# Two-layer transformer with two attention kinds and a squared-ReLU MLP

A Trainium2 kernel in raw Bass, and a series of changes to it. Each change is traced through the code, then its result is given.

SP loads float32 weight packs into the two slots of `raw`. ScalarE rounds each pack into the high part of one of four slots of `w`, and GpSimd, or the Vector engine for the first packs, subtracts to form the low part; `w_hi` and `w_ready` count the two steps. TensorE forms three products per chunk of a pack into PSUM, and the Vector engine scales sums and adds those of the output and down projections into the residual `x`, which is held as eight chunks of 128 rows. `tile_done` and `d_drained` return weight slots and PSUM banks. At the end of the last layer the final two chunks are computed in halves of 256 columns, the final norm's statistics are formed per half, and chunk pairs of `x` are scaled, then stored by SP and ScalarE.

## The inputs

The reference program's inputs, by name, type and shape:

~~~text
x: float32 [1, 512, 1024]
positions: int32 [512]
attn_norm: float32 [2, 1024]
w_in: float32 [2, 1024, 2304]
sb_norm: float32 [2, 512]
swa_norm: float32 [2, 512]
sinks: float32 [2, 8]
w_out: float32 [2, 1024, 1024]
mlp_norm: float32 [2, 1024]
w_up: float32 [2, 1024, 4096]
w_down: float32 [2, 4096, 1024]
final_norm: float32 [1024]
~~~

## The kernel

This version passes the check below. Parts that the changes do not touch are left out, as marked.

~~~python
from contextlib import ExitStack
import numpy as np
import concourse.bass as bass
from concourse import mybir
F32 = mybir.dt.float32
F32R = mybir.dt.float32r
I32 = mybir.dt.int32
ALU = mybir.AluOpType
ACT = mybir.ActivationFunctionType
AX = mybir.AxisListType
P = 128
DM = 1024
T = 512
DEPTH = 2
DH = 64
SB_HEADS, SWA_HEADS, KV_HEADS = 8, 8, 2
SB_W, SWA_W = SB_HEADS * DH, SWA_HEADS * DH
PAIRS = SB_HEADS // 2
D_FF = 4 * DM
EPS = 1e-6
NEG = -1e30
THETA = 10000.0
KC = DM // P
NB = T // P
SCALE = DH ** -0.5
IN_TILES = 18
OUT_PACKS = KC // 2
QUARTERS = 4
SWA_OUT, SB_OUT = IN_TILES, IN_TILES + OUT_PACKS
MLP_AT = IN_TILES + 2 * OUT_PACKS
PACKS = MLP_AT + QUARTERS * 2 * KC
SPLIT_SLOTS = 4
RAW_SLOTS = 2
AHEAD = SPLIT_SLOTS - 1
GAINS = KC + KC + KC
SWA_TILE = IN_TILES
SB_TILE = SWA_TILE + KC
MLP_TILE = SB_TILE + KC
CLOSING = (KC - 2, KC - 1)
VECTOR_SCALES, GPSIMD_SCALES = [[0, 2], list(range(0, KC, 2))], [4, 6]
STORES = [[(0, c) for c in range(0, KC, 2)] + [(1, 0), (1, 4)], [(1, 2), (1, 6)]]
HALF = T // 2
DENSE = MLP_TILE + QUARTERS * 2 * KC
TILES_0 = [
    ("sbk", 0), ("sbq", 0), ("swq", 0), ("swq", 1), ("sbv", 0), ("swk", 0), ("swv", 0), ("sbq", 1),
    ("sbk", 1), ("swq", 2), ("swq", 3), ("sbv", 1), ("sbk", 2), ("sbq", 2), ("sbk", 3), ("sbv", 2),
    ("sbq", 3), ("sbv", 3),
]
TILES_1 = [
    ("sbq", 0), ("swq", 0), ("swk", 0), ("swq", 1), ("sbv", 0), ("sbk", 0), ("swv", 0), ("sbq", 1),
    ("sbk", 1), ("swq", 2), ("swq", 3), ("sbk", 2), ("sbv", 1), ("sbq", 2), ("sbk", 3), ("sbv", 2),
    ("sbv", 3), ("sbq", 3),
]
COLUMN_BLOCK = {"sbq": 0, "sbk": 4, "sbv": 8, "swq": 12, "swk": 16, "swv": 17}
Z_AT = {0: 0, 1: 512, 3: 896, 2: 1024}
Z_LEN = {j: T - P * j for j in range(NB)}
Z_ALL = sum(Z_LEN.values())
LAST_HEAD = SB_HEADS - 1
PIECE_BLOCKS = ((1, 2, 3), (0,))
PIECE_SUMS = [sorted(((j, jj) for j in blocks for jj in range(j, NB)), key=lambda pair: pair[1]) for blocks in PIECE_BLOCKS]
PIECE_LAST = (2, 0)
PIECE_COLUMNS = (slice(Z_AT[1], Z_ALL), slice(0, Z_AT[1]))
PIECES = 2 * SB_HEADS
# ... lines 64 to 106 left out
    def __init__(self, tiles, order):
        self.tiles = tiles
        self.tile_of = {kind: t for t, kind in enumerate(tiles)}
        self.steps = [(word.rstrip("0123456789"), int(word.lstrip("ABCDEFGHKLMNOPQRSTUVWX")))
                      for word in order.split()]
        self.w_use = self.numbered("WS", "WT", "NA", "NW", "NS")
        self.w_norm = {"attention": self.w_use["NA", 0], "swa": self.w_use["NW", 0], "sb": self.w_use["NS", 0],
                       "mlp": len(self.w_use)}
        self.o_use = self.numbered("BA", "WA")
        self.th_use, self.tl_use, self.vl_use = self.numbered("TH"), self.numbered("TL"), self.numbered("VL")
        self.vt_use, self.re_use = self.numbered("VT"), self.numbered("RE")
        self.scaled = self.numbered("TE", "RA")
    def numbered(self, *kinds):
        return {s: n for n, s in enumerate(x for x in self.steps if x[0] in kinds)}
PLANS = [Plan(TILES_0, ORDER_0), Plan(TILES_1, ORDER_1)]
W_USES = len(PLANS[0].w_use) + 1
O_USES = len(PLANS[0].o_use)
QK_TILES, V_TILES = len(PLANS[0].th_use), len(PLANS[0].vl_use)
ROPE_TILES = len(PLANS[0].re_use)
SCALES = len(PLANS[0].scaled)
SWA_STEPS = SWA_HEADS // 4 * NB
SWA_CHUNKS = SWA_HEADS // 2
NORMS = {"attention": 0, "swa": 1, "sb": 2, "mlp": 3}
assert all(p.w_norm["attention"] < p.w_norm["swa"] < p.w_norm["sb"] for p in PLANS)
CREDIT = SPLIT_SLOTS
SPLIT_AT = {0: (MLP_AT - 1, MLP_AT), 2: (MLP_AT + 1,), 4: (MLP_AT + 2,)}
ADDS = KC - 1
START, PASSES = 0, 2 * DEPTH
FULL_AT = [0] + [KC + ADDS * k for k in range(PASSES)]
ADDED_AT = [0, 0]
for k in range(1, PASSES):
    ADDED_AT.append(ADDED_AT[-1] + (ADDS if k % 2 else ADDS - 1))
TWO_PI = 2 * np.pi
ROUND = 1.5 * 2.0 ** 23
PI_BELOW = 3.1415925
def pieces(value, bits, n):
    out = []
    for _ in range(n):
        unit = 2.0 ** (np.floor(np.log2(abs(value))) - bits + 1)
        out.append(float(np.round(value / unit) * unit))
        value -= out[-1]
    return out
TWO_PI_PARTS = pieces(TWO_PI, 12, 3)
def slot_of(p):
    return p % SPLIT_SLOTS
def last_tile(p):
    if p < 0:
        return p
    if p < IN_TILES:
        return p
    if p < MLP_AT:
        return SWA_TILE + 2 * (p - SWA_OUT) + 1
    return MLP_TILE + p - MLP_AT
def free_after(p):
    return last_tile(p - SPLIT_SLOTS)
def build(nc, x_in, positions, weights, gains_in, sinks_in, inv_freq_in, out):
    with ExitStack() as ctx:
        def sb(name, shape, dtype=F32):
            return ctx.enter_context(nc.sbuf_tensor(name, shape, dtype))
        def sem(name):
            return ctx.enter_context(nc.semaphore(name))
        Z3 = ctx.enter_context(nc.psum_tensor("Z", [P, 3, T], F32))
        O = ctx.enter_context(nc.psum_tensor("O", [P, T], F32))
        DW = ctx.enter_context(nc.psum_tensor("DW", [P, 4, T], F32))
        D, W = DW[:, 0:2, :], DW[:, 2:4, :]
        z_main = Z3[:, :, :].rearrange("p a b -> p (a b)")[:, 0:Z_ALL]
        z_last = DW[:, 1:4, :].rearrange("p a b -> p (a b)")[:, 0:Z_ALL]
        Z = [z_last if n == LAST_HEAD else z_main for n in range(SB_HEADS)]
# ... lines 175 to 230 left out
        def v_part(kind, j, f):
            heads = vsw[:, :, :, :] if kind == "swv" else vst[:, j % 2]
            return heads.rearrange("p j a d -> p (j a) d")[:, :, f * DH:(f + 1) * DH]
        def qk_part(kind, j, f):
            return {"swq": qsw[:, j % 2, f]}[kind]
        def head(a):
            return slice(a * DH, (a + 1) * DH)
        def gain_of(l, i):
            return gains[:, l * GAINS + i:l * GAINS + i + 1]
        work0, work1 = work[:, 0, 0:T], work[:, 0, T:2 * T]
# ... lines 241 to 244 left out
        first_half = [slice(0, KC // 2), slice(KC // 2, KC)]
        columns = [slice(h * HALF, (h + 1) * HALF) for h in range(2)]
        closing_bank = [[D[:, (MLP_TILE + KC + d + 1) % 2, 0:HALF] for d in CLOSING],
                        [Z3[:, i, 0:HALF] for i in range(2)]]
        raw_in = [sem(f"raw_in{i}") for i in range(RAW_SLOTS)]
        x_loaded = [sem(f"x_loaded{c}") for c in range(KC)]
        positions_loaded, sinks_loaded, gains_loaded, out_stored = map(sem, (
            "positions_loaded", "sinks_loaded", "gains_loaded", "out_stored"))
        raw_half, w_half_hi, w_half, gained = map(sem, ("raw_half", "w_half_hi", "w_half", "gained"))
        tile_done, half_done, vt_done, w_full, z_full, zx_full, o_full = map(sem, (
            "tile_done", "half_done", "vt_done", "w_full", "z_full", "zx_full", "o_full"))
        (w_hi, kf_hi, v_hi, sb_ln, sb_hi, z_drained, sb_ahi, swa_exp, pt_hi, o_moved, n_ln, n_exp, mw_hi, mb_hi, x_hi,
         sq_full, mlp_relu, mlp_hi, trig, kf_moved, swa_sq) = map(sem, (
             "w_hi", "kf_hi", "v_hi", "sb_ln", "sb_hi", "z_drained", "sb_ahi", "swa_exp", "pt_hi", "o_moved",
             "n_ln", "n_exp", "mw_hi", "mb_hi", "x_hi", "sq_full", "mlp_relu", "mlp_hi", "trig", "kf_moved", "swa_sq"))
        (d_drained, scaled, qk_ready, v_ready, w_drained, sb_sp, sb_split, swa_max, swa_rcp, pt_ready,
         o_drained, swa_o, sb_o, mw_norm, mw_ready, mb_ready, x_full, xa_ready, xm_ready, mlp_sq, u_ready, angle,
         start_summed, y_vector, closing_rms) = map(sem, (
             "d_drained", "scaled", "qk_ready", "v_ready", "w_drained", "sb_sp", "sb_split",
             "swa_max", "swa_rcp", "pt_ready", "o_drained", "swa_o", "sb_o", "mw_norm", "mw_ready", "mb_ready",
             "x_full", "xa_ready", "xm_ready", "mlp_sq", "u_ready", "angle",
             "start_summed", "y_vector", "closing_rms"))
        (w_ready, sb_alo, masks, sq_added, start_added, swa_p, swa_summed, turned_sin, y_gpsimd) = map(sem, (
            "w_ready", "sb_alo", "masks", "sq_added", "start_added", "swa_p", "swa_summed", "turned_sin", "y_gpsimd"))
        x_dram = x_in.rearrange("(c p) t -> p c t", p=P)
        out_dram = out.rearrange("(c p) t -> p c t", p=P)
        block = ctx.enter_context(nc.Block())
        rms_o = [O[:, columns[h]] for h in range(2)]
        def both_by_rms(h, c, rms):
            both = x[:, c:c + 2, columns[h]]
            return both, both, rms.unsqueeze(1).to_broadcast([P, 2, HALF]), ALU.mult
        def gains_applied(h, c):
            return KC + 2 * h if c in CLOSING else KC - len(CLOSING)
        def wait_scaled(engine, h, c):
            if c in VECTOR_SCALES[h]:
                engine.wait_ge(y_vector, h * len(VECTOR_SCALES[0]) + VECTOR_SCALES[h].index(c) + 1)
            else:
                engine.wait_ge(y_gpsimd, GPSIMD_SCALES.index(c) + 1)
        @block.sync
        def _(sp_):
            sp_.dma_start(raw[:, 0, first_half[0]], weights[0][:, 0:KC // 2 * P]).then_inc(raw_half, 16)
            sp_.dma_start(x[:, 1], x_dram[:, 1]).then_inc(x_loaded[1], 16)
            sp_.dma_start(raw[:, 0, first_half[1]], weights[0][:, KC // 2 * P:]).then_inc(raw_in[0], 16)
            for c in range(3, KC):
                sp_.dma_start(x[:, c], x_dram[:, c]).then_inc(x_loaded[c], 16)
            sp_.dma_start(raw[:, 1], weights[1]).then_inc(raw_in[1], 16)
            sp_.dma_start(posi, positions.partition_broadcast(P)).then_inc(positions_loaded, 16)
            sp_.dma_start(inv_freq[:, :], inv_freq_in).then_inc(positions_loaded, 16)
            sp_.dma_start(sinks[:, :], sinks_in.partition_broadcast(P)).then_inc(sinks_loaded, 16)
            def load(at, n):
                sp_.wait_ge(w_ready, at + n + 1)
                sp_.dma_start(raw[:, n % RAW_SLOTS], weights[bass.ds(at + n + RAW_SLOTS, 1)].rearrange(
                    "a p k -> p (a k)")).then_inc(raw_in[n % RAW_SLOTS], 16)
            for n in range(AHEAD):
                sp_.wait_ge(w_ready, n + 1)
                sp_.dma_start(raw[:, n % RAW_SLOTS], weights[n + RAW_SLOTS]).then_inc(raw_in[n % RAW_SLOTS], 16)
            for l, plan in enumerate(PLANS):
                for step, n in plan.steps:
                    if step == "CL":
                        load(l * PACKS, n)
                last = l == DEPTH - 1
                with sp_.Fori(MLP_AT // 2 - 1, PACKS // 2 - 2 if last else (PACKS + AHEAD - 1) // 2) as i:
                    for n in (1, 2):
                        load(l * PACKS + i * RAW_SLOTS, n)
                if last:
                    load(l * PACKS, PACKS - AHEAD)
            for n in range(RAW_SLOTS):
                sp_.wait_ge(raw_in[n], PACKS // 2 * DEPTH * 16)
            for h, c in STORES[0]:
                wait_scaled(sp_, h, c)
                sp_.dma_start(out_dram[:, c:c + 2, columns[h]], x[:, c:c + 2, columns[h]]).then_inc(out_stored, 16)
            sp_.wait_ge(out_stored, 16 * KC)
        @block.tensor
        def _(pe):
            def products(slot, bank, rhs, chunks, at0, first, last, ready=None):
                for i, c in enumerate(chunks):
                    if ready is not None:
                        ready(c)
                    k, start, stop = at0 + i, first and i == 0, last and i == len(chunks) - 1
                    pe.matmul(bank, w[:, slot, 0, k], rhs[:, 0, c], start=start, stop=False)
                    pe.matmul(bank, w[:, slot, 0, k], rhs[:, 1, c], start=False, stop=False)
                    mm = pe.matmul(bank, w[:, slot, 1, k], rhs[:, 0, c], start=False, stop=stop)
                return mm
            def take(l, p, tile, q=0):
                pe.wait_ge(w_ready, l * PACKS + q * 2 * KC + p + 1)
                pe.wait_ge(d_drained, l * DENSE + q * 2 * KC + tile + 1)
            def add_norm(squares, start, stop):
                return pe.matmul(W[:, 0, :], minus_one[:, :].bitcast(F32), squares, start=start, stop=stop)
            def norm_sum(k):
                pe.wait_ge(sq_added, ADDED_AT[k] + ADDS - 1)
                add_norm(acc[:, 0, :], True, False)
                pe.wait_ge(sq_full, FULL_AT[k] + ADDS)
                add_norm(sq[1], False, True).then_inc(w_full, 1)
            pe.sem_inc(tile_done, CREDIT)
            for l, plan in enumerate(PLANS):
                for step, n in plan.steps:
                    if step == "T":
                        def ready(i):
                            pe.wait_ge(xa_ready, l * KC + i + 1)
                        if l == 0 and n == 0:
                            pe.wait_ge(w_half, 1)
                        else:
                            pe.wait_ge(w_ready, l * PACKS + n + 1)
                        if n < 2 or n > 5:
                            pe.wait_ge(d_drained, l * DENSE + n + 1)
# ... lines 350 to 352 left out
                    elif step == "U":
                        def ready(i):
                            pe.wait_ge(xa_ready, l * KC + i + 1)
                        if l == 0 and n == 0:
                            pe.wait_ge(w_ready, 1)
                        products(slot_of(l * PACKS + n), tile_bank[n], xa, range(KC // 2, KC), KC // 2, False, True,
                                 ready if n == 0 else None).then_inc(tile_done, 1)
                    elif step == "NP":
                        pe.wait_ge(masks, 5)
                        pe.wait_ge(w_drained, 1)
                        pe.wait_ge(start_added, 1)
# ... lines 364 to 366 left out
                    elif step == "NA":
                        if l == 0:
                            pe.wait_ge(start_summed, 2)
                            add_norm(sq_start[4], False, True).then_inc(w_full, 1)
                        else:
                            pe.wait_ge(w_drained, l * W_USES + plan.w_norm["attention"] + 1)
                            norm_sum(2 * l)
                    elif step == "NW":
                        pe.wait_ge(swa_summed, l * SWA_STEPS + SWA_STEPS)
                        pe.wait_ge(w_drained, l * W_USES + plan.w_norm["swa"] + 1)
                        add_norm(acc[:, 0, :], True, True).then_inc(w_full, 1)
# ... lines 378 to 489 left out
                    def ready(i):
                        pe.wait_ge(mb_ready, l * PAIRS + i + 1)
# ... lines 492 to 499 left out
                        def ready(i):
                            pe.wait_ge(xm_ready, l * KC + i + 1)
# ... lines 502 to 510 left out
                        def ready(i):
                            pe.wait_ge(u_ready, l * QUARTERS * KC + q * KC + i + 1)
# ... lines 513 to 524 left out
            def closing_products(h, i):
                p = MLP_AT + KC + CLOSING[i]
                slot = slot_of((DEPTH - 1) * PACKS + p)
                if h == 0:
                    take(DEPTH - 1, p, MLP_TILE + KC + CLOSING[i], QUARTERS - 1)
                for k in range(KC):
                    for a, b in ((0, 0), (0, 1), (1, 0)):
                        mm = pe.matmul(closing_bank[h][i], w[:, slot, a, k], u[:, b, k, columns[h]],
                                       start=k == a == b == 0, stop=k == KC - 1 and a == 1)
                mm.then_inc(half_done, 1)
            def closing_norm(h):
                sums = W[:, h, columns[h]]
                pe.wait_ge(w_drained, DEPTH * W_USES + 1)
                pe.wait_ge(sq_added, ADDED_AT[PASSES] + ADDS - len(CLOSING))
                pe.matmul(sums, minus_one[:, :].bitcast(F32), acc[:, 0, columns[h]], start=True, stop=False)
                for i, d in enumerate(CLOSING):
                    pe.wait_ge(sq_full, FULL_AT[PASSES] + ADDS - len(CLOSING) + 2 * h + i + 1)
                    mm = pe.matmul(sums, minus_one[:, :].bitcast(F32), sq[d % 2][:, columns[h]], start=False, stop=i == 1)
                mm.then_inc(w_full, 1)
# ... lines 544 to 550 left out
        def _(act):
            def split(l, p, q=0):
                n = q * 2 * KC + p
                at_layer = p % PACKS
                free = free_after(at_layer) + (DENSE if p >= PACKS else q * 2 * KC)
                act.wait_ge(raw_in[p % 2], l * (PACKS // 2 * 16) + q * (KC * 16) + (p // 2 + 1) * 16)
                act.wait_ge(tile_done, l * DENSE + free + 1 + CREDIT)
                act.activation(w[:, slot_of(l * PACKS + p), 0], raw[:, p % 2], ACT.Identity).then_inc(w_hi, 1)
            def norm_exp(use, width, dst, sums=W[:, 0, :]):
                act.wait_ge(w_full, use + 1)
                act.activation(dst, sums, ACT.Ln, scale=-1.0 / width, bias=eps[:, :]).then_inc(n_ln, 1)
                act.drain()
                act.activation(dst, dst, ACT.Exp, scale=-0.5).then_inc(n_exp, 1)
            def chunk_hi(dst, count, c, gain):
                act.wait_ge(x_full, count + 1)
                act.activation(dst[:, 0, c], x[:, c], ACT.Identity, scale=gain).then_inc(x_hi, 1)
            def chunk_square(k, c):
                if c == 0:
                    act.activation(acc[:, 0], x[:, c], ACT.Square)
                else:
                    act.wait_ge(sq_added, ADDED_AT[k] + max(c - 2, 0))
                    act.activation(sq[c % 2], x[:, c], ACT.Square).then_inc(sq_full, 1)
# ... lines 573 to 575 left out
            def first_split(p):
                act.wait_ge(raw_in[p % 2], (p // 2 + 1) * 16)
                act.activation(w[:, slot_of(p), 0], raw[:, p % 2], ACT.Identity).then_inc(w_hi, 1)
            def half_split(h):
                at = first_half[h]
                act.activation(w[:, 0, 0, at], raw[:, 0, at], ACT.Identity).then_inc(w_half_hi if h == 0 else w_hi, 1)
            def first_square(c):
                act.activation(sq_start[c], x[:, c], ACT.Square).then_inc(sq_full, 1)
# ... lines 584 to 598 left out
            for l, plan in enumerate(PLANS):
                for step, n in plan.steps:
# ... lines 601 to 690 left out
                    elif step == "WH":
                        act.wait_ge(w_full, l * W_USES + plan.w_use["WT", n] + 1)
                        kb = 0 if n % NB else 1
                        if n:
                            act.wait_ge(o_full, l * O_USES + plan.o_use["WA", n - 1] + 1)
                        act.activation(pt[:, 0, kb:], W[:, kb:], ACT.Identity).then_inc(pt_hi, 1)
                    elif step == "WO":
                        act.wait_ge(o_full, l * O_USES + plan.o_use["WA", n] + 1)
                        act.activation(other[0:DH, 0:2 * P], O[DH:P, 0:2 * P], ACT.Identity)
                        act.activation(other[DH:P, 0:2 * P], O[0:DH, 2 * P:T], ACT.Identity).then_inc(o_moved, 1)
                    elif step == "SQ":
                        pair, b = divmod(n, NB)
                        act.wait_ge(swa_o, l * SWA_STEPS + n + 1)
                        if n > 1:
                            act.wait_ge(swa_summed, l * SWA_STEPS + n - 1)
                        act.activation(sq_w[:, n % 2], osw[:, 2 * pair:2 * pair + 2, b * P:(b + 1) * P], ACT.Square
                                       ).then_inc(swa_sq, 1)
                    elif step == "MH":
                        act.wait_ge(mw_norm, l * SWA_CHUNKS + n + 1)
                        act.activation(mix_swa[:, 0, n], osw[:, n], ACT.Identity,
                                       scale=gain_of(l, KC + PAIRS + n)).then_inc(mw_hi, 1)
                for d in range(KC):
                    for p in SPLIT_AT.get(d, ()):
# ... lines 714 to 716 left out
                def quarter(q, first, last):
                    for c in range(KC):
                        split(l, MLP_AT + c + AHEAD, q)
                        act.wait_ge(tile_done, l * DENSE + q * 2 * KC + MLP_TILE + c + 1 + CREDIT)
                        act.activation(relu[c % 2], D[:, (MLP_TILE + c + 1) % 2], ACT.Relu).then_inc(mlp_relu, 1)
                        act.wait_ge(mlp_sq, l * QUARTERS * KC + q * KC + c + 1)
                        act.activation(u[:, 0, c], kf[:, c % 2], ACT.Identity).then_inc(mlp_hi, 1)
                        if first and c == 3:
                            norm_exp(l * W_USES + plan.w_norm["mlp"], DM, work1)
                    for d in range(KC):
# ... lines 727 to 730 left out
                        if last:
# ... lines 732 to 737 left out
                            if l + 1 == DEPTH:
                                act.drain()
                                act.activation(x[:, d], x[:, d], ACT.Identity, scale=gain_of(DEPTH, d)).then_inc(gained, 1)
                            if l + 1 < DEPTH and d == KC - 1:
                                chunk_hi(xa, l * 2 * KC + KC + d, d, gain_of(l, GAINS + d))
                quarter(0, True, False)
                with act.Fori(1, QUARTERS - 1) as q:
                    quarter(q, False, False)
                quarter(QUARTERS - 1, False, True)
            def closing_square(h, i):
                d = CLOSING[i]
                act.wait_ge(x_full, DEPTH * 2 * KC - len(CLOSING) + 2 * h + i + 1)
                act.wait_ge(sq_added, ADDED_AT[PASSES] + d - 2)
                act.activation(sq[d % 2][:, columns[h]], x[:, d, columns[h]], ACT.Square).then_inc(sq_full, 1)
            def closing_exp(h):
                norm_exp(DEPTH * W_USES + h, DM, work1[:, columns[h]], W[:, h, columns[h]])
            def closing_gain(h, i):
                d = CLOSING[i]
                act.activation(x[:, d, columns[h]], x[:, d, columns[h]], ACT.Identity, scale=gain_of(DEPTH, d)).then_inc(gained, 1)
            closing_square(0, 0)
            closing_square(0, 1)
            closing_square(1, 0)
            closing_exp(0)
            closing_gain(0, 0)
            closing_gain(0, 1)
            closing_gain(1, 0)
            closing_square(1, 1)
            act.drain()
            closing_gain(1, 1)
            closing_exp(1)
            for h, c in STORES[1]:
                wait_scaled(act, h, c)
                act.dma_start(out_dram[:, c:c + 2, columns[h]], x[:, c:c + 2, columns[h]]).then_inc(out_stored, 16)
        @block.gpsimd
        def _(pool):
            def split(l, p, q=0):
                pool.wait_ge(w_hi, l * PACKS + q * 2 * KC + p + 1)
                slot = slot_of(l * PACKS + p)
                pool.tensor_tensor(w[:, slot, 1], raw[:, p % 2], w[:, slot, 0].bitcast(F32), ALU.subtract
                                   ).then_inc(w_ready, 1)
            def add_squares(k, c):
                if c and (k % 2 or c < KC - 1) and (k < PASSES or c not in CLOSING):
                    pool.wait_ge(sq_full, FULL_AT[k] + c)
                    pool.tensor_tensor(acc[:, 0], acc[:, 0], sq[c % 2], ALU.add)
                    pool.drain().then_inc(sq_added, 1)
            def constant(dst, value, fill, compare, base, step, channel):
                pool.memset(dst, value)
                pool.drain()
                pool.affine_select(out=dst, in_=dst, compare_op=compare, fill=fill, base=base,
                                   pattern=[[step, dst.shape[1]]], channel_multiplier=channel)
                pool.drain()
# ... lines 789 to 795 left out
            pool.affine_select(out=window, in_=window, compare_op=ALU.is_gt, fill=NEG, base=0,
                               pattern=[[1, 2 * P]], channel_multiplier=-1)
            pool.drain().then_inc(masks, 1)
            for dst, src in ((ident_r, diag), (minus_tri, tri), (minus_one, row), (band, window)):
                pool.tensor_copy(dst[:, :], src).then_inc(masks, 1)
            pool.wait_ge(sq_full, 2)
            pool.wait_ge(w_ready, 2)
            pool.tensor_tensor(sq_start[0], sq_start[0], sq_start[1], ALU.add).then_inc(start_added, 1)
            split(0, 2)
            pool.memset(group_rows[:, :], 0.0)
# ... lines 806 to 809 left out
            for l, plan in enumerate(PLANS):
                for step, n in plan.steps:
                    if step == "CL":
                        split(l, n)
                    elif step == "XL":
                        h, at_ = n // 2, PIECE_COLUMNS[n % 2]
                        pool.wait_ge(sb_ahi, l * PIECES + n + 1)
                        pool.tensor_tensor(at[:, 1, at_], work[:, h % 2, at_], at[:, 0, at_].bitcast(F32), ALU.subtract
                                           ).then_inc(sb_alo, 1)
                    elif step == "RM":
                        pool.wait_ge(kf_moved, l * ROPE_TILES + plan.re_use["RE", n] + 1)
                        pool.wait_ge(trig, 1)
                        pool.tensor_tensor(kf[:, n % 2], kf[:, n % 2], sin[:, :], ALU.mult).then_inc(turned_sin, 1)
                    elif step == "WN":
                        at0 = 0 if n % NB else P
                        pool.wait_ge(swa_rcp, l * SWA_STEPS + n + 1)
                        pool.tensor_tensor(probs[:, :, at0:], probs[:, :, at0:],
                                           small[:, 4, :].unsqueeze(2).to_broadcast([P, 4, 2 * P - at0]),
                                           ALU.mult).then_inc(swa_p, 1)
                    elif step == "SA":
                        total = acc[:, 0, n % NB * P:(n % NB + 1) * P]
                        pool.wait_ge(swa_sq, l * SWA_STEPS + n + 1)
                        if n < NB:
                            pool.tensor_tensor(total, sq_w[:, n % 2, 0], sq_w[:, n % 2, 1], ALU.add)
                        else:
                            for i in range(2):
                                pool.tensor_tensor(total, total, sq_w[:, n % 2, i], ALU.add)
                                pool.drain()
                        pool.drain().then_inc(swa_summed, 1)
                for d in range(KC):
                    for p in SPLIT_AT.get(d, ()):
                        split(l, p)
                    add_squares(2 * l + 1, d)
                with pool.Fori(0, QUARTERS - 1) as q:
                    for p in range(MLP_AT + AHEAD, MLP_AT + AHEAD + 2 * KC):
                        split(l, p, q)
                for c in range(KC):
                    p = MLP_AT + c + AHEAD
                    split(l, p, QUARTERS - 1)
                for d in range(KC):
                    p = MLP_AT + KC + d + AHEAD
                    if d < KC - AHEAD:
                        split(l, p, QUARTERS - 1)
                    elif l + 1 < DEPTH:
                        split(l, PACKS + d - (KC - AHEAD))
                    add_squares(2 * l + 2, d)
            pool.wait_ge(closing_rms, 1)
            for c in GPSIMD_SCALES:
                pool.wait_ge(gained, gains_applied(0, c))
                pool.tensor_tensor(*both_by_rms(0, c, rms_a[:, columns[0]])).then_inc(y_gpsimd, 1)
        @block.vector
        def _(dve):
            def norm_mean(count, width, mean, sums=W[:, 0, :]):
                dve.wait_ge(n_ln, count + 1)
                dve.tensor_scalar(mean, sums, -1.0 / width, EPS, ALU.mult, ALU.add).then_inc(w_drained, 1)
            def norm_refine(count, mean, guess, dst):
                dve.drain()
                dve.wait_ge(n_exp, count + 1)
                dve.scalar_tensor_tensor(dst, mean, -0.5, guess, ALU.mult, ALU.mult)
                dve.drain()
                dve.tensor_tensor(dst, dst, guess, ALU.mult)
                dve.drain()
                dve.scalar_tensor_tensor(dst, dst, 1.5, guess, ALU.add, ALU.mult)
                dve.drain()
            def chunk_lo(dst, count, c, gain, ready):
                dve.wait_ge(x_hi, count + 1)
                dve.scalar_tensor_tensor(dst[:, 1, c], x[:, c], gain, dst[:, 0, c].bitcast(F32), ALU.mult,
                                         ALU.subtract).then_inc(ready, 1)
            def half_split(h):
                at = first_half[h]
                return dve.tensor_tensor(w[:, 0, 1, at], raw[:, 0, at], w[:, 0, 0, at].bitcast(F32), ALU.subtract)
            def first_split(p):
                dve.wait_ge(w_hi, p + 1)
                dve.tensor_tensor(w[:, slot_of(p), 1], raw[:, p % 2], w[:, slot_of(p), 0].bitcast(F32), ALU.subtract
                                  ).then_inc(w_ready, 1)
            dve.sem_inc(d_drained, 2)
            dve.sem_inc(w_drained, 1)
# ... lines 887 to 890 left out
            for c in range(KC):
                chunk_lo(xa, c, c, gains[:, c:c + 1], xa_ready)
                if c == 1:
                    dve.wait_ge(w_hi, 1)
                    half_split(1).then_inc(w_ready, 1)
            first_split(1)
            dve.wait_ge(positions_loaded, 32)
            dve.tensor_copy(count, posi)
            dve.drain()
            dve.tensor_scalar(theta, count, inv_freq[:, 0:1], None, ALU.mult)
            dve.drain()
            dve.tensor_scalar(count, theta, 1.0 / TWO_PI, ROUND, ALU.mult, ALU.add)
            dve.drain()
            dve.tensor_scalar(count, count, ROUND, None, ALU.subtract)
            dve.drain()
            dve.wait_ge(sinks_loaded, 16)
            dve.tensor_scalar(neg_sink[:, :], sinks[:, :], -1.0, None, ALU.mult)
            dve.wait_ge(sq_full, 4)
            dve.tensor_tensor(sq_start[2], sq_start[2], sq_start[3], ALU.add).then_inc(start_summed, 1)
            for c in (4, 6):
                dve.wait_ge(sq_full, c + 2)
                dve.tensor_tensor(sq_start[c], sq_start[c], sq_start[c + 1], ALU.add)
            dve.drain()
            dve.tensor_tensor(sq_start[4], sq_start[4], sq_start[6], ALU.add).then_inc(start_summed, 1)
            for l, plan in enumerate(PLANS):
                for step, n in plan.steps:
                    if step == "NAD":
                        norm_mean(l * len(NORMS) + NORMS["attention"], DM, work0)
                    elif step == "NAF":
                        norm_refine(l * len(NORMS) + NORMS["attention"], work0, work1, rms_a[:, :])
                    elif step == "AG":
                        if n == 0:
                            dve.tensor_scalar(turns, count, ROUND * 2048, None, ALU.add)
                        elif n == 1:
                            dve.tensor_scalar(turns, turns, ROUND * 2048, None, ALU.subtract)
                        elif n == 2:
# ... lines 927 to 954 left out
                    elif step == "RS":
                        dve.wait_ge(kf_moved, l * ROPE_TILES + plan.re_use["RE", n] + 1)
                        dve.wait_ge(trig, 1)
                        dve.tensor_tensor(tile_bank[n], tile_bank[n], cos[:, :], ALU.mult)
                        dve.drain()
                    elif step == "RA":
                        dve.wait_ge(turned_sin, l * ROPE_TILES + plan.re_use["RE", n] + 1)
                        dve.tensor_tensor(tile_bank[n], tile_bank[n], kf[:, n % 2], ALU.add).then_inc(scaled, 1)
                    elif step == "TL":
                        kind, j = plan.tiles[n]
# ... lines 965 to 1059 left out
                    elif step == "OE":
                        tile = SWA_TILE + n
                        dve.wait_ge(tile_done, l * DENSE + tile + 1 + CREDIT)
                        dve.tensor_tensor(x[:, n], swa_bank[n % len(swa_bank)], x[:, n], ALU.add).then_inc(d_drained, 1)
                for d in range(KC):
                    tile = SB_TILE + d
# ... lines 1066 to 1068 left out
                    dve.drain()
                    dve.tensor_tensor(x[:, d], bank, x[:, d], ALU.add).then_inc(d_drained, 1)
                    dve.drain().then_inc(x_full, 1)
                    if d:
# ... lines 1073 to 1075 left out
                def quarter(q, first, last):
                    for c in range(KC):
                        count = l * QUARTERS * KC + q * KC + c
                        dve.wait_ge(mlp_relu, count + 1)
                        dve.tensor_tensor(kf[:, c % 2], relu[c % 2], relu[c % 2], ALU.mult).then_inc(mlp_sq, 1)
                        dve.sem_inc(d_drained, 1)
                        dve.wait_ge(mlp_hi, count + 1)
                        dve.tensor_tensor(u[:, 1, c], kf[:, c % 2], u[:, 0, c].bitcast(F32), ALU.subtract
                                          ).then_inc(u_ready, 1)
# ... lines 1085 to 1090 left out
                    for d in range(KC):
# ... lines 1092 to 1096 left out
                        dve.drain()
                        dve.tensor_tensor(x[:, d], D[:, (tile + 1) % 2], x[:, d], ALU.add).then_inc(d_drained, 1)
                        if last:
                            dve.drain().then_inc(x_full, 1)
# ... lines 1101 to 1104 left out
                quarter(0, True, False)
                with dve.Fori(1, QUARTERS - 1) as q:
                    quarter(q, False, False)
                quarter(QUARTERS - 1, False, True)
            def closing_add(h, i):
                bank, chunk = closing_bank[h][i], x[:, CLOSING[i], columns[h]]
                dve.wait_ge(half_done, 2 * h + i + 1)
                dve.tensor_tensor(bank, bank, rms2[:, columns[h]], ALU.mult)
                dve.drain()
                dve.tensor_tensor(chunk, bank, chunk, ALU.add)
                dve.drain().then_inc(x_full, 1)
            def closing_mean(h):
                norm_mean(DEPTH * len(NORMS) + h, DM, rms_o[h], W[:, h, columns[h]])
            def closing_refine(h):
                guess = work1[:, columns[h]]
                dve.drain()
                dve.wait_ge(n_exp, DEPTH * len(NORMS) + h + 1)
                dve.scalar_tensor_tensor(rms_o[h], rms_o[h], -0.5, guess, ALU.mult, ALU.mult)
                dve.drain()
                dve.tensor_tensor(rms_o[h], rms_o[h], guess, ALU.mult)
                dve.drain()
                if h == 0:
                    dve.scalar_tensor_tensor(rms_a[:, columns[h]], rms_o[h], 1.5, guess, ALU.add, ALU.mult).then_inc(closing_rms, 1)
                dve.scalar_tensor_tensor(rms_o[h], rms_o[h], 1.5, guess, ALU.add, ALU.mult)
                dve.drain()
            def closing_scale(h, c):
                dve.wait_ge(gained, gains_applied(h, c))
                dve.tensor_tensor(*both_by_rms(h, c, rms_o[h])).then_inc(y_vector, 1)
            closing_add(0, 0)
            closing_add(0, 1)
            closing_add(1, 0)
            closing_mean(0)
            closing_refine(0)
            closing_add(1, 1)
            closing_scale(0, 0)
            closing_scale(0, 2)
            closing_mean(1)
            closing_refine(1)
            for c in VECTOR_SCALES[1]:
                closing_scale(1, c)
def kernel(**inputs):
    import concourse.bacc as bacc
    from concourse.bass_utils import run_bass_kernel_spmd
    a = {k: np.ascontiguousarray(v) for k, v in inputs.items()}
    group = SWA_HEADS // KV_HEADS
    pairs = [h for e in range(PAIRS) for h in (e, group + e)]
    swa_rows = np.concatenate([np.arange(h * DH, (h + 1) * DH) for h in pairs])
    in_columns = np.arange(a["w_in"].shape[2])
    turn = np.arange(P).reshape(2, 2, DH // 2).transpose(1, 0, 2).reshape(-1)
    in_columns[3 * SB_W:3 * SB_W + SWA_W] = 3 * SB_W + swa_rows.reshape(PAIRS, P)[:, turn].reshape(-1)
    in_columns[3 * SB_W + SWA_W:3 * SB_W + SWA_W + P] = 3 * SB_W + SWA_W + turn
    def pack(part):
        return part.reshape(KC, P, P).transpose(1, 0, 2)
    order, gains, sinks = [], [], []
    for l in range(DEPTH):
        w_in, w_out, w_up, w_down = a["w_in"][l][:, in_columns], a["w_out"][l], a["w_up"][l], a["w_down"][l]
        for kind, j in PLANS[l].tiles:
            m = COLUMN_BLOCK[kind] + j
            order.append(pack(w_in[:, m * P:(m + 1) * P]))
        for rows in (SB_W + swa_rows, np.arange(SB_W)):
            for k in range(OUT_PACKS):
                order.append(pack(np.concatenate([w_out[rows, d * P:(d + 1) * P] for d in (2 * k, 2 * k + 1)])))
        for q in range(QUARTERS):
            for c in range(KC):
                order.append(pack(w_up[:, (q * KC + c) * P:(q * KC + c + 1) * P]))
            for d in range(KC):
                order.append(pack(w_down[q * DM:(q + 1) * DM, d * P:(d + 1) * P]))
        gains += [a["attn_norm"][l], a["sb_norm"][l], a["swa_norm"][l][swa_rows], a["mlp_norm"][l]]
        sinks += [a["sinks"][l][[g * group + 2 * t + i for t in range(group // 2) for g in range(KV_HEADS)
                                 for i in range(2)]]]
    weights = np.stack(order).reshape(PACKS * DEPTH, P, KC * P)
    gains = np.concatenate(gains + [a["final_norm"]]).reshape(-1, P).T
    half = DH // 2
    inv_freq = np.tile((1.0 / (THETA ** (np.arange(half) * (2.0 / DH)))).astype(np.float32), P // half)[:, None]
    inv_freq[:DH] *= -1
    arrays = {
        "in_x": a["x"][0].T, "in_positions": a["positions"][None, :], "in_weights": weights, "in_gains": gains,
        "in_sinks": np.concatenate(sinks)[None, :], "in_inv_freq": inv_freq,
    }
    arrays = {k: np.ascontiguousarray(v) for k, v in arrays.items()}
    nc = bacc.Bacc("TRN2", target_bir_lowering=False, num_devices=1, dynamic_dma_scratch_size=512)
    args = [nc.dram_tensor(k, v.shape, mybir.dt.from_np(v.dtype), kind="ExternalInput").ap() for k, v in arrays.items()]
    args.append(nc.dram_tensor("out_x", (DM, T), F32, kind="ExternalOutput").ap())
    build(nc, *args)
    r = run_bass_kernel_spmd(nc, [arrays], core_ids=[0])
    return np.ascontiguousarray(r.results[0]["out_x"].T)[None]
~~~

## The check

Each version is built for the chip and then run in the instruction-level simulator with its race detector on. The run must end, and the outputs must be finite and agree with the reference within bounds. A version can fail by a data race (a PSUM bank conflict among them), a semaphore race, a deadlock, NaN or inf, wrong values, a read of memory that it has not written, or a refusal by the build. The simulator fills memory that was never written with NaN and refuses most reads of bytes that still belong to an earlier tile.

## Change 1, to the kernel above

~~~diff
--- before.py
+++ after.py
@@ -37,8 +37,8 @@
 SB_TILE = SWA_TILE + KC
 MLP_TILE = SB_TILE + KC
 CLOSING = (KC - 2, KC - 1)
-VECTOR_SCALES, GPSIMD_SCALES = [[0, 2], list(range(0, KC, 2))], [4, 6]
-STORES = [[(0, c) for c in range(0, KC, 2)] + [(1, 0), (1, 4)], [(1, 2), (1, 6)]]
+VECTOR_SCALES, GPSIMD_SCALES = [[0, 2], [2, 4, 6]], [[4, 6], [0]]
+STORES = [[(0, c) for c in range(0, KC, 2)] + [(1, 2), (1, 4)], [(1, 0), (1, 6)]]
 HALF = T // 2
 DENSE = MLP_TILE + QUARTERS * 2 * KC
 TILES_0 = [
@@ -254,9 +254,9 @@
         tile_done, half_done, vt_done, w_full, z_full, zx_full, o_full = map(sem, (
             "tile_done", "half_done", "vt_done", "w_full", "z_full", "zx_full", "o_full"))
         (w_hi, kf_hi, v_hi, sb_ln, sb_hi, z_drained, sb_ahi, swa_exp, pt_hi, o_moved, n_ln, n_exp, mw_hi, mb_hi, x_hi,
-         sq_full, mlp_relu, mlp_hi, trig, kf_moved, swa_sq) = map(sem, (
+         sq_full, mlp_relu, mlp_hi, trig, kf_moved, swa_sq, rms_moved) = map(sem, (
              "w_hi", "kf_hi", "v_hi", "sb_ln", "sb_hi", "z_drained", "sb_ahi", "swa_exp", "pt_hi", "o_moved",
-             "n_ln", "n_exp", "mw_hi", "mb_hi", "x_hi", "sq_full", "mlp_relu", "mlp_hi", "trig", "kf_moved", "swa_sq"))
+             "n_ln", "n_exp", "mw_hi", "mb_hi", "x_hi", "sq_full", "mlp_relu", "mlp_hi", "trig", "kf_moved", "swa_sq", "rms_moved"))
         (d_drained, scaled, qk_ready, v_ready, w_drained, sb_sp, sb_split, swa_max, swa_rcp, pt_ready,
          o_drained, swa_o, sb_o, mw_norm, mw_ready, mb_ready, x_full, xa_ready, xm_ready, mlp_sq, u_ready, angle,
          start_summed, y_vector, closing_rms) = map(sem, (
@@ -279,7 +279,7 @@
             if c in VECTOR_SCALES[h]:
                 engine.wait_ge(y_vector, h * len(VECTOR_SCALES[0]) + VECTOR_SCALES[h].index(c) + 1)
             else:
-                engine.wait_ge(y_gpsimd, GPSIMD_SCALES.index(c) + 1)
+                engine.wait_ge(y_gpsimd, h * len(GPSIMD_SCALES[0]) + GPSIMD_SCALES[h].index(c) + 1)
         @block.sync
         def _(sp_):
             sp_.dma_start(raw[:, 0, first_half[0]], weights[0][:, 0:KC // 2 * P]).then_inc(raw_half, 16)
@@ -754,6 +754,9 @@
             def closing_gain(h, i):
                 d = CLOSING[i]
                 act.activation(x[:, d, columns[h]], x[:, d, columns[h]], ACT.Identity, scale=gain_of(DEPTH, d)).then_inc(gained, 1)
+            def rms_copy(h):
+                act.wait_ge(closing_rms, h + 1)
+                act.activation(rms_a[:, columns[h]], rms_o[h], ACT.Identity).then_inc(rms_moved, 1)
             closing_square(0, 0)
             closing_square(0, 1)
             closing_square(1, 0)
@@ -761,10 +764,12 @@
             closing_gain(0, 0)
             closing_gain(0, 1)
             closing_gain(1, 0)
+            rms_copy(0)
             closing_square(1, 1)
             act.drain()
             closing_gain(1, 1)
             closing_exp(1)
+            rms_copy(1)
             for h, c in STORES[1]:
                 wait_scaled(act, h, c)
                 act.dma_start(out_dram[:, c:c + 2, columns[h]], x[:, c:c + 2, columns[h]]).then_inc(out_stored, 16)
@@ -853,10 +858,11 @@
                     elif l + 1 < DEPTH:
                         split(l, PACKS + d - (KC - AHEAD))
                     add_squares(2 * l + 2, d)
-            pool.wait_ge(closing_rms, 1)
-            for c in GPSIMD_SCALES:
-                pool.wait_ge(gained, gains_applied(0, c))
-                pool.tensor_tensor(*both_by_rms(0, c, rms_a[:, columns[0]])).then_inc(y_gpsimd, 1)
+            for h in range(2):
+                pool.wait_ge(rms_moved, h + 1)
+                for c in GPSIMD_SCALES[h]:
+                    pool.wait_ge(gained, gains_applied(h, c))
+                    pool.tensor_tensor(*both_by_rms(h, c, rms_a[:, columns[h]])).then_inc(y_gpsimd, 1)
         @block.vector
         def _(dve):
             def norm_mean(count, width, mean, sums=W[:, 0, :]):
@@ -1116,17 +1122,8 @@
             def closing_mean(h):
                 norm_mean(DEPTH * len(NORMS) + h, DM, rms_o[h], W[:, h, columns[h]])
             def closing_refine(h):
-                guess = work1[:, columns[h]]
-                dve.drain()
-                dve.wait_ge(n_exp, DEPTH * len(NORMS) + h + 1)
-                dve.scalar_tensor_tensor(rms_o[h], rms_o[h], -0.5, guess, ALU.mult, ALU.mult)
-                dve.drain()
-                dve.tensor_tensor(rms_o[h], rms_o[h], guess, ALU.mult)
-                dve.drain()
-                if h == 0:
-                    dve.scalar_tensor_tensor(rms_a[:, columns[h]], rms_o[h], 1.5, guess, ALU.add, ALU.mult).then_inc(closing_rms, 1)
-                dve.scalar_tensor_tensor(rms_o[h], rms_o[h], 1.5, guess, ALU.add, ALU.mult)
-                dve.drain()
+                norm_refine(DEPTH * len(NORMS) + h, rms_o[h], work1[:, columns[h]], rms_o[h])
+                dve.sem_inc(closing_rms, 1)
             def closing_scale(h, c):
                 dve.wait_ge(gained, gains_applied(h, c))
                 dve.tensor_tensor(*both_by_rms(h, c, rms_o[h])).then_inc(y_vector, 1)
~~~

Half 1's chunk pair 0 moves from the Vector engine to GpSimd, and `rms_copy` on ScalarE now fills `rms_a` from `rms_o[h]` after `closing_refine`, which calls `norm_refine`. Two things are to be checked: whether `closing_rms` and `rms_moved` order each write of `rms_o` and `rms_a` before its readers without a circular wait, and whether every `wait_scaled` count on `y_vector` and `y_gpsimd` implies its pair is scaled.

`norm_refine` ends in `dve.drain()` before `dve.sem_inc(closing_rms, 1)`. `rms_copy(h)` waits for h + 1 there, and GpSimd for h + 1 on `rms_moved`. `rms_copy(0)` stands behind `closing_exp(0)`, which feeds `closing_refine(0)`, and `closing_add(1, 1)` needs no ScalarE copy. Writes precede readers and no circle forms. `y_vector` counts 1, 2 for half 0 and 3, 4, 5 for pairs 2, 4, 6 of half 1; `y_gpsimd` counts 1, 2, then 2 + 0 + 1 = 3. Those match `wait_scaled`.

What decides is `O`: 512 float32 per partition are 2048 bytes, one PSUM bank for both `rms_o` halves. After its increment the Vector engine runs `closing_add(1, 1)` and `closing_scale(0, 0)`, which reads `rms_o[0]` once `gained` is 6, a count reached ahead of `rms_copy(0)`. `rms_moved` is awaited by GpSimd alone.

So ScalarE's read and the Vector engine's read of that bank are unordered. The Trainium skill's PSUM page says such reads collide and return wrong data on the chip. `rms_copy(1)` against `closing_scale(1, 2)` repeats it later.

Verdict: it fails with a data race.

Result: the version failed with a data race.

~~~text
PsumBankConflict: PSUM bank conflict (core 0): DVE READ(O) and the earlier Activation READ(O) both use PSUM bank 3, partitions 0-31, and nothing orders them: the earlier instruction is Activation instruction #873 and engine DVE is only synchronized with Activation instructions through #869. Two engines may not access one 2048-byte PSUM bank within the same 32-partition quadrant at the same time, reads included and whether or not their bytes overlap (here partitions 0-127 on Activation and 0-127 on DVE): the bank is one single-ported RAM per partition and the hardware does not arbitrate. On trn2 the NEFF runs to completion and NRT reports TRAINIUM_NC_ERROR_TYPE_PSUM_COLLISION (NRT_EXEC_COMPLETED_WITH_ERR, code 1004), a colliding read can return corrupted data and a colliding Activation or DVE write is mostly dropped; measured for every pairing of a PE write, an Activation read or write and a DVE read or write in one block, clean across quadrants and across banks. Order the two with a semaphore wait, or put them on different banks. (neuron-cc's scheduler fences such pairs, in a pass concourse does not run; Tile serializes the accesses to each PSUM bank.)
[cut]
~~~

## Change 2, to the kernel above

~~~diff
--- before.py
+++ after.py
@@ -259,27 +259,16 @@
              "n_ln", "n_exp", "mw_hi", "mb_hi", "x_hi", "sq_full", "mlp_relu", "mlp_hi", "trig", "kf_moved", "swa_sq"))
         (d_drained, scaled, qk_ready, v_ready, w_drained, sb_sp, sb_split, swa_max, swa_rcp, pt_ready,
          o_drained, swa_o, sb_o, mw_norm, mw_ready, mb_ready, x_full, xa_ready, xm_ready, mlp_sq, u_ready, angle,
-         start_summed, y_vector, closing_rms) = map(sem, (
+         start_summed, y_ready) = map(sem, (
              "d_drained", "scaled", "qk_ready", "v_ready", "w_drained", "sb_sp", "sb_split",
              "swa_max", "swa_rcp", "pt_ready", "o_drained", "swa_o", "sb_o", "mw_norm", "mw_ready", "mb_ready",
              "x_full", "xa_ready", "xm_ready", "mlp_sq", "u_ready", "angle",
-             "start_summed", "y_vector", "closing_rms"))
-        (w_ready, sb_alo, masks, sq_added, start_added, swa_p, swa_summed, turned_sin, y_gpsimd) = map(sem, (
-            "w_ready", "sb_alo", "masks", "sq_added", "start_added", "swa_p", "swa_summed", "turned_sin", "y_gpsimd"))
+             "start_summed", "y_ready"))
+        (w_ready, sb_alo, masks, sq_added, start_added, swa_p, swa_summed, turned_sin) = map(sem, (
+            "w_ready", "sb_alo", "masks", "sq_added", "start_added", "swa_p", "swa_summed", "turned_sin"))
         x_dram = x_in.rearrange("(c p) t -> p c t", p=P)
         out_dram = out.rearrange("(c p) t -> p c t", p=P)
         block = ctx.enter_context(nc.Block())
-        rms_o = [O[:, columns[h]] for h in range(2)]
-        def both_by_rms(h, c, rms):
-            both = x[:, c:c + 2, columns[h]]
-            return both, both, rms.unsqueeze(1).to_broadcast([P, 2, HALF]), ALU.mult
-        def gains_applied(h, c):
-            return KC + 2 * h if c in CLOSING else KC - len(CLOSING)
-        def wait_scaled(engine, h, c):
-            if c in VECTOR_SCALES[h]:
-                engine.wait_ge(y_vector, h * len(VECTOR_SCALES[0]) + VECTOR_SCALES[h].index(c) + 1)
-            else:
-                engine.wait_ge(y_gpsimd, GPSIMD_SCALES.index(c) + 1)
         @block.sync
         def _(sp_):
             sp_.dma_start(raw[:, 0, first_half[0]], weights[0][:, 0:KC // 2 * P]).then_inc(raw_half, 16)
@@ -311,7 +300,7 @@
             for n in range(RAW_SLOTS):
                 sp_.wait_ge(raw_in[n], PACKS // 2 * DEPTH * 16)
             for h, c in STORES[0]:
-                wait_scaled(sp_, h, c)
+                sp_.wait_ge(y_ready, h * KC + c + 2)
                 sp_.dma_start(out_dram[:, c:c + 2, columns[h]], x[:, c:c + 2, columns[h]]).then_inc(out_stored, 16)
             sp_.wait_ge(out_stored, 16 * KC)
         @block.tensor
@@ -751,22 +740,14 @@
                 act.activation(sq[d % 2][:, columns[h]], x[:, d, columns[h]], ACT.Square).then_inc(sq_full, 1)
             def closing_exp(h):
                 norm_exp(DEPTH * W_USES + h, DM, work1[:, columns[h]], W[:, h, columns[h]])
-            def closing_gain(h, i):
-                d = CLOSING[i]
-                act.activation(x[:, d, columns[h]], x[:, d, columns[h]], ACT.Identity, scale=gain_of(DEPTH, d)).then_inc(gained, 1)
             closing_square(0, 0)
             closing_square(0, 1)
             closing_square(1, 0)
             closing_exp(0)
-            closing_gain(0, 0)
-            closing_gain(0, 1)
-            closing_gain(1, 0)
             closing_square(1, 1)
-            act.drain()
-            closing_gain(1, 1)
             closing_exp(1)
             for h, c in STORES[1]:
-                wait_scaled(act, h, c)
+                act.wait_ge(y_ready, h * KC + c + 2)
                 act.dma_start(out_dram[:, c:c + 2, columns[h]], x[:, c:c + 2, columns[h]]).then_inc(out_stored, 16)
         @block.gpsimd
         def _(pool):
@@ -853,10 +834,6 @@
                     elif l + 1 < DEPTH:
                         split(l, PACKS + d - (KC - AHEAD))
                     add_squares(2 * l + 2, d)
-            pool.wait_ge(closing_rms, 1)
-            for c in GPSIMD_SCALES:
-                pool.wait_ge(gained, gains_applied(0, c))
-                pool.tensor_tensor(*both_by_rms(0, c, rms_a[:, columns[0]])).then_inc(y_gpsimd, 1)
         @block.vector
         def _(dve):
             def norm_mean(count, width, mean, sums=W[:, 0, :]):
@@ -1114,33 +1091,32 @@
                 dve.tensor_tensor(chunk, bank, chunk, ALU.add)
                 dve.drain().then_inc(x_full, 1)
             def closing_mean(h):
-                norm_mean(DEPTH * len(NORMS) + h, DM, rms_o[h], W[:, h, columns[h]])
+                norm_mean(DEPTH * len(NORMS) + h, DM, work0[:, columns[h]], W[:, h, columns[h]])
             def closing_refine(h):
-                guess = work1[:, columns[h]]
-                dve.drain()
-                dve.wait_ge(n_exp, DEPTH * len(NORMS) + h + 1)
-                dve.scalar_tensor_tensor(rms_o[h], rms_o[h], -0.5, guess, ALU.mult, ALU.mult)
-                dve.drain()
-                dve.tensor_tensor(rms_o[h], rms_o[h], guess, ALU.mult)
-                dve.drain()
-                if h == 0:
-                    dve.scalar_tensor_tensor(rms_a[:, columns[h]], rms_o[h], 1.5, guess, ALU.add, ALU.mult).then_inc(closing_rms, 1)
-                dve.scalar_tensor_tensor(rms_o[h], rms_o[h], 1.5, guess, ALU.add, ALU.mult)
-                dve.drain()
+                norm_refine(DEPTH * len(NORMS) + h, work0[:, columns[h]], work1[:, columns[h]], rms_a[:, columns[h]])
             def closing_scale(h, c):
-                dve.wait_ge(gained, gains_applied(h, c))
-                dve.tensor_tensor(*both_by_rms(h, c, rms_o[h])).then_inc(y_vector, 1)
+                rms = rms_a[:, columns[h]]
+                if c in CLOSING:
+                    dve.scalar_tensor_tensor(x[:, c, columns[h]], x[:, c, columns[h]], gain_of(DEPTH, c), rms,
+                                             ALU.mult, ALU.mult).then_inc(y_ready, 1)
+                else:
+                    both = x[:, c:c + 2, columns[h]]
+                    dve.tensor_tensor(both, both, rms.unsqueeze(1).to_broadcast([P, 2, HALF]), ALU.mult).then_inc(y_ready, 2)
             closing_add(0, 0)
             closing_add(0, 1)
             closing_add(1, 0)
             closing_mean(0)
             closing_refine(0)
             closing_add(1, 1)
+            dve.wait_ge(gained, KC - len(CLOSING))
             closing_scale(0, 0)
             closing_scale(0, 2)
             closing_mean(1)
+            closing_scale(0, 4)
             closing_refine(1)
-            for c in VECTOR_SCALES[1]:
+            closing_scale(0, KC - 2)
+            closing_scale(0, KC - 1)
+            for c in (0, 2, 4, KC - 2, KC - 1):
                 closing_scale(1, c)
 def kernel(**inputs):
     import concourse.bacc as bacc
~~~

All closing scales move to the Vector engine under one semaphore, `y_ready`, with the `CLOSING` gains folded into `closing_scale` and the closing statistics kept in `work0` and `rms_a`. Two things are to be checked: whether each store's `y_ready` count is reached only after its own pair is scaled, and whether ScalarE's squares and gains on a chunk of `x` finish before `closing_scale` overwrites it.

`closing_scale` adds 2 to `y_ready` for a pair and 1 for a closing chunk. Half 0's calls for 0, 2, 4, 6, 7 bring it to 2, 4, 6, 7, 8, and half 1's bring it to 10, 12, 14, 15, 16. The stores wait for `h * KC + c + 2`: 2, 4, 6, 8, then 10, 12, 14, 16. Each increment sits on the scaling instruction, and the Trainium skill's PSUM page calls VectorE's queue strict FIFO, so each count means that its pair is scaled.

`closing_refine(0)` needs `closing_exp(0)` and so `closing_norm(0)`. That waits for five adds on `sq_added`, which take chunks 1 to 5 into the `acc` that holds chunk 0's square, and for `sq_full` through half 0's two closing squares. `dve.wait_ge(gained, KC - len(CLOSING))` holds the first scale until six gains are written.

Chunks 6 and 7 are scaled after `closing_refine(1)`, whose `closing_norm(1)` waits for half 1's two closing squares. ScalarE's accesses therefore finish before each overwrite, and its store waits come after `closing_exp(1)`, so no circle forms.

Verdict: it passes the check.

Result: the version passed the check.

## Change 3, on top of change 2

~~~diff
--- before.py
+++ after.py
@@ -37,8 +37,8 @@
 SB_TILE = SWA_TILE + KC
 MLP_TILE = SB_TILE + KC
 CLOSING = (KC - 2, KC - 1)
-VECTOR_SCALES, GPSIMD_SCALES = [[0, 2], list(range(0, KC, 2))], [4, 6]
-STORES = [[(0, c) for c in range(0, KC, 2)] + [(1, 0), (1, 4)], [(1, 2), (1, 6)]]
+VECTOR_SCALES, GPSIMD_SCALES = [[0, 2], [2, 4, 6]], [[4, 6], [0]]
+STORES = [[(0, c) for c in range(0, KC, 2)] + [(1, 2), (1, 4)], [(1, 0), (1, 6)]]
 HALF = T // 2
 DENSE = MLP_TILE + QUARTERS * 2 * KC
 TILES_0 = [
~~~

The change rewrites `VECTOR_SCALES` and `GPSIMD_SCALES` and swaps half 1's chunk pairs 0 and 2 between the two store lists in `STORES`. Two things are to be checked: whether each store's wait for `h * KC + c + 2` on `y_ready` still covers the scaling of its own pair, and whether the two lists together store every pair of both halves once, so that `out_stored` reaches `16 * KC`.

In the version it starts from, the stores wait on `y_ready` directly, and `wait_scaled` with the loops that read `VECTOR_SCALES` and `GPSIMD_SCALES` is gone. The Vector engine's scales bring `y_ready` to 2, 4, 6, 7, 8 for half 0 and 10, 12, 14, 15, 16 for half 1. Under `h * KC + c + 2` SP now waits for 2, 4, 6, 8, 12, 14, and ScalarE for 10 and 16. Pair (1, 0) is complete at 10, (1, 2) at 12, (1, 4) at 14 and (1, 6) at 16, so the count belongs to the pair and not to the queue that stores it.

SP's list holds (0, 0), (0, 2), (0, 4), (0, 6), (1, 2), (1, 4); ScalarE's holds (1, 0), (1, 6). Those are four pairs of each half, once each, in disjoint blocks of `out_dram`.

Eight stores of 16 give 128, which is `16 * KC`. The Trainium skill's DMA page says only a full count shows that data has landed, and SP waits for that full total. No scale waits for a store, so the moved stores close no circle.

Verdict: it passes the check.

Result: the version passed the check.
